# A change to a kernel

A Trainium2 kernel in raw Bass. Each change is traced through the code before it is run; then its result is given, and at the end why.

## The inputs

From the reference program:

~~~python
D_MODEL = 1024
BATCH = 1
SEQ = 256
DEPTH = 2
N_A_LAYERS = (DEPTH + 1) // 2
N_B_LAYERS = DEPTH // 2
DIFF_HEAD_DIM = 64
DIFF_V_DIM = 2 * DIFF_HEAD_DIM
DIFF_HEADS = D_MODEL // DIFF_V_DIM
MOBA_HEAD_DIM = 64
MOBA_HEADS = D_MODEL // MOBA_HEAD_DIM
MOBA_BLOCK = 256
MOBA_TOPK = 3
D_FF = 4 * D_MODEL
REL_BUCKETS = 32
REL_MAX_DIST = 128
REL_HEADS = 2 * DIFF_HEADS
Q_BLOCK = 128
DEEPNORM_ALPHA = (2 * DEPTH) ** 0.25
DEEPNORM_BETA = (8 * DEPTH) ** -0.25
LN_EPS = 1e-5
N_MIXERS = 2
N_HEADS = 16
HEAD_DIM = 64
ATTN_WIDTH = N_HEADS * HEAD_DIM
NSA_KV_GROUPS = 4
NSA_Q_PER_GROUP = N_HEADS // NSA_KV_GROUPS
CMP_BLOCK = 32
CMP_STRIDE = 16
CMP_HIDDEN = 2 * HEAD_DIM
SLC_BLOCK = 64
SLC_TOPK = 16
WINDOW = 512
FORCE_SCORE = 1.0e4
NSA_IN_COLS = ATTN_WIDTH + 6 * NSA_KV_GROUPS * HEAD_DIM + 3 * N_HEADS
FOX_IN_COLS = 3 * ATTN_WIDTH + N_HEADS
FOX_F_BIAS_INIT = 3.0
ROPE_THETA = 10000.0
PEER_HEADS = 8
PEER_N_KEYS = 128
PEER_N_EXPERTS = PEER_N_KEYS * PEER_N_KEYS
def setup_inputs(seed=0):
    out = dict(first_inputs(seed))
    for name, value in second_inputs(seed + 1).items():
        if name != "x":
            out[name + "_2"] = value
    return out
def setup_inputs(seed=0):
    import zlib
    import numpy as np
    out = dict(_drawn_inputs(seed))
    spreads = {}
    factors = {'lam_a': 8.0,
     'subln_a': 8.0,
     'l0_attn_norm_2': 6.565,
     'l0_cmp_pe_k_2': 8.0,
     'l0_cmp_pe_v_2': 8.0,
     'l0_ffn_norm_2': 8.0,
     'l0_peer_wq_2': 3.946,
     'l0_peer_keys_2': 3.954,
     'l0_peer_u_2': 4.386,
     'l0_peer_v_2': 3.958,
     'l1_attn_norm_2': 6.081,
     'l1_f_bias_2': 4.15,
     'l1_ffn_norm_2': 8.0,
     'l1_peer_wq_2': 4.276,
     'l1_peer_keys_2': 4.287,
     'l1_peer_u_2': 4.701,
     'l1_peer_v_2': 4.228,
     'final_norm_2': 2.791}
    for name, (base, spread) in spreads.items():
        noise = np.random.default_rng([zlib.crc32(name.encode()), seed]).standard_normal(out[name].shape)
        drawn = base * np.exp(spread * noise) if base else spread * noise
        out[name] = __import__('jax').numpy.asarray(drawn.astype(out[name].dtype))
    for name, factor in factors.items():
        out[name] = (out[name] * factor).astype(out[name].dtype)
    return out
~~~

## The kernel

This version passes the check below. Parts that the changes do not touch are left out, as marked.

~~~python
from contextlib import ExitStack
import math
import numpy as np
import concourse.bass as bass
from concourse import mybir
F32 = mybir.dt.float32
F32R = mybir.dt.float32r
U32 = mybir.dt.uint32
ALU = mybir.AluOpType
ACT = mybir.ActivationFunctionType
AX = mybir.AxisListType
P = 128
SEQ = 256
TILES = SEQ // P
D = 1024
KT = D // P
D_FF = 4 * D
NC = 512
PANEL = KT * NC
HD = 64
HEADS = 16
PAIRS = HEADS // 2
ALPHA = (2 * 2) ** 0.25
LN_EPS = 1e-5
RMS_EPS = 1e-6
# ... lines 26 to 40 left out
PCOLS = 3 * D
# ... lines 42 to 63 left out
SMALL = {"wgate": KT * 48, "w2k": GROUPS * 2 * HD, "w2v": GROUPS * HD, "pe": 2 * GROUPS * CMP_KT,
         "wf": KT * HEADS}
# ... lines 66 to 90 left out
    cc = np.arange(CW)
# ... lines 92 to 101 left out
    large = exact + (np.log(nf / exact) / math.log(MAX_DIST / exact) * (BUCKETS - exact)).astype(np.int32)
    bucket = np.where(n < exact, n, np.minimum(large, BUCKETS - 1))
    lines = np.zeros((P, 2, LINE), np.float32)
    lines[:BUCKETS, 0] = (bucket[None, :] == np.arange(BUCKETS)[:, None]) & (rel >= 0)[None, :]
    lines[:, 1] = np.where(rel >= 0, 0.0, NEG)
    return c, lines
KIND = ["diff", "block", "selected", "window", "forget"]
VALUES = [2 * D, 2 * D, D + 3 * GROUPS * HD, D + 5 * GROUPS * HD, 2 * D]
GAIN_ROWS = [(0, 2), (2, 2), (4, 2), (6, 2), (8, 1), (9, 1), (10, 1), (11, 1), (12, 1)]
WIDTH = {"in0": 6, "out0": 2, "in1": 6, "out1": 2, "nsa": 5, "nsa_out": 2, "wq0": 4, "fox": 6, "fox_out": 2,
# ... lines 112 to 120 stand in the diff
    s = [("setup", None), ("lines", None)]
    for layer in range(2):
        s += [("turn", "h"), ("dense", f"in{layer}")]
        if layer == 0:
# ... lines 125 to 131 stand in the diff
                           ("place", None), ("placed", None), ("attend", 2), ("attend", 3), ("cmp_max", None),
                           ("cmp_exp", None), ("cmp_norm", None), ("cmp_turn", None), ("cmp_turned", None),
                           ("cmp_out", None), ("cmp_add", None), ("turn", "o"), ("dense", "nsa_out")]
    s += experts(0)
    s += rms_norm(None) + [("turn", "xn"), ("dense", "fox"), ("forget_in", None), ("forget_log", None),
                           ("forget_out", None), ("attend", 4), ("turn", "o"), ("dense", "fox_out")]
    s += experts(1)
    return s + rms_norm(None) + [("store", None)]
SCHEDULE = schedule()
BUSY = {'ln_sums': 3, 'ln_apply': 2, 'rms_sums': 3, 'rms_apply': 2, 'widen': 2, 'placed': 5, 'forget_in': 1, 'forget_log': 1, 'forget_out': 1, 'head_sums': 1, 'head_apply': 3, 'cmp_max': 1, 'cmp_exp': 1, 'cmp_norm': 3, 'turn': 2}
NEXT = [name if kind == "dense" else f"mlp{name}" for (step, _), (kind, name) in zip(SCHEDULE, SCHEDULE[1:])
# ... lines 143 to 151 stand in the diff
          probe=None):
    lines_dram = nc.dram_tensor("bias_lines", (HEADS, P, LINE), F32).ap()
    with ExitStack() as ctx:
        def sb(name, shape, dt=F32):
            return ctx.enter_context(nc.sbuf_tensor(name, shape, dt))
        def sem(name):
            return ctx.enter_context(nc.semaphore(name))
        h = sb("h", [P, TILES, D])
        gain = sb("gain", [P, 2, 2 * D])
        xn = sb("xn", [P, TILES, D])
        o = sb("o", [P, TILES, D])
        cst = sb("cst", [P, C_COLS])
        smallw = sb("smallw", [P, S_COLS_SMALL])
        fb_row = sb("fb_row", [P, HEADS])
        subln_row = sb("subln_row", [P, 2 * HD])
        lam_row = sb("lam_row", [P, 4 * HD])
        stat = sb("stat", [P, 64])
        bstat = sb("bstat", [P, TILES, 2, 6])
        gates = sb("gates", [P, TILES, 3 * HEADS])
        logf8 = sb("logf8", [P, TILES, HEADS])
        zf = sb("zf", [P, 2, TILES, HEADS])
        rb = sb("rb", [BUCKETS, HEADS])
        gate_w = sb("gate_w", [P, TILES, SLOTS])
        experts = sb("experts", [P, TILES, SLOTS], U32)
        zero = sb("zero", [P, P])
# ... lines 177 to 185 left out
        HI_AT = HEADS * S_COLS
# ... lines 187 to 192 left out
        ps = ctx.enter_context(nc.psum_tensor("ps", [P, 8, NC], F32))
# ... lines 194 to 201 left out
        linemask = xn[0:HEADS, 0, LINE:2 * LINE]
        lines = xn[0:HEADS, 1, 0:LINE]
        class Cut:
            def __init__(self, at=0, region=None):
                self.at, self.region = at, Z if region is None else region
            def __call__(self, *dims, dt=None, parts=P):
# ... lines 208 to 213 left out
                if len(dims) > 1:
                    names = "abcde"[:len(dims)]
                    a = a.rearrange(f"p ({' '.join(names)}) -> p {' '.join(names)}",
                                    **{k: v for k, v in zip(names[1:], dims[1:])})
                return a
        z = Cut()
        bias = z(HEADS, S_COLS)
        att_at = z.at
        stage = [z(TILES, 2, P) for _ in range(2)]
        fstage = [z(2, TILES, P) for _ in range(2)]
        qkT = [z(SEQ + CW + SEQ) for _ in range(2)]
        turned_qk = [over(a, [[SEQ + CW, 2], [1, SEQ]]) for a in qkT]
        S = [z(2, S_COLS) for _ in range(2)]
        PT = [z(2, S_COLS) for _ in range(2)]
        otmp = [z(4 * P) for _ in range(2)]
        z = Cut(0)
        cmp_s = z(TILES, HEADS, CW)
# ... lines 231 to 233 left out
        cstage = [z(TILES, P) for _ in range(2)]
        T2 = [z(SEQ) for _ in range(2)]
        blk = [z(CMP_KT, 2, CW) for _ in range(2)]
        hid_act = [z(2 * P, parts=2 * CW) for _ in range(2)]
# ... lines 238 to 241 left out
        rot = [z(2 * GROUPS * HD) for _ in range(2)]
# ... lines 243 to 248 left out
        qs = [z(TILES, 2 * P) for _ in range(2)]
        qT = [z(2, TILES, P) for _ in range(2)]
        ks = [z(2, N_KEYS) for _ in range(2)]
        z = Cut(0, pj[:, 0, 2 * D:])
# ... lines 253 to 259 left out
        z = Cut(0, pj[:, 1, 2 * D:])
# ... lines 261 to 268 left out
        ks1 = scratch[:, 0:2 * N_KEYS].rearrange("p (a b) -> p a b", a=2)
        eq = scratch[:, 0:SLOTS * TOPK].rearrange("p (a b) -> p a b", a=SLOTS)
        z = Cut(0)
        urow = [z(D) for _ in range(RING)]
        vrow = [z(D) for _ in range(RING)]
        diag = [z(P) for _ in range(RING)]
        phase_end = sem("phase_end")
        first_loaded = sem("first_loaded")
        loaded = sem("loaded")
        lines_ready = sem("lines_ready")
        lines_out = sem("lines_out")
        lines_in = sem("lines_in")
        landed = [sem(f"panel_landed{s}") for s in range(2)]
        panel_used = sem("panel_used")
        gain_landed = sem("gain_landed")
        keys_landed = sem("keys_landed")
        out_landed = sem("out_landed")
        line_done = sem("line_done")
        xt_done = sem("xt_done")
# ... lines 288 to 293 stand in the diff
        proj_ready = sem("proj_ready")
        proj_read = sem("proj_read")
        small_done = sem("small_done")
        staged = sem("staged")
        qk_done = sem("qk_done")
        qk_ready = sem("qk_ready")
        s_done = sem("s_done")
        s_read = sem("s_read")
        max_ready = sem("max_ready")
        p_ready = sem("p_ready")
        pt_done = sem("pt_done")
# ... lines 305 to 353 left out
        def _(sp):
# ... lines 355 to 369 left out
        def _(pe):
# ... lines 371 to 376 left out
            def transposed(src, t):
                if NORMED[turns]:
                    pe.wait_ge(normed, TILES * sum(NORMED[:turns]) + t + 1)
                for kt in range(KT):
                    at = (kt % 4) * P
                    last = tr(ps[:, 4 + 2 * t + kt // 4, at:at + P], src[:, t, kt * P:(kt + 1) * P], ident)
                    if kt % 4 == 3:
                        last.then_inc(xt_done, 1)
            def turned(t):
                pe.wait_ge(xt_ready, 2 * TILES * turns + 2 * t + 2)
# ... lines 387 to 393 left out
            def project(first, split, count, done, between):
                def one(i2, u, between=None):
                    slot = (first + u) % 2
                    parts = ring_hi[:, slot, :], ring_lo[:, slot, :]
                    pe.wait_ge(proj_read, i2 * 2 + (2 * (done + u) + 2))
# ... lines 399 to 428 left out
            def attend(call):
# ... lines 430 to 496 left out
            def mlp(layer, between):
                base, first = MLP_CH * layer, FIRST[f"mlp{layer}"]
                def split_step(rel, i, c):
                    pe.wait_ge(lo_ready, i * (2 * CHUNKS) + (CHUNKS * (SPLIT[f"mlp{layer}"] + rel) + c + 1))
# ... lines 501 to 523 left out
                def down(j, rel, i=0, start=False, stop=False):
# ... lines 525 to 527 left out
                    def one(k, t):
                        for n in range(2):
                            at = k * D + n * NC
# ... lines 531 to 622 left out
            def expert_out(tile):
                t = tile % TILES
                banks, any_row = [2 * t, 2 * t + 1], const("upto")
                for c in banks:
                    mm(ps[:, c, :], zero[:, :], any_row, start=True, stop=False)
                with pe.Fori(0, SLOTS // RING) as j:
                    for s in range(RING):
                        pe.wait_ge(v_landed[s], j * 16 + 16 * (tile * (SLOTS // RING) + 1))
                        pe.wait_ge(diag_ready, j * RING + (tile * SLOTS + s + 1))
                        for c in range(2):
                            last = mm(ps[:, banks[c], :], diag[s], vrow[s][:, c * NC:(c + 1) * NC],
                                      start=False, stop=False)
                        last.then_inc(v_used, 1)
# ... lines 636 to 642 stand in the diff
                    turns += 1
                    source = {"h": h, "xn": xn, "o": o}[arg]
                    transposed(source, 0)
                elif step == "dense":
                    project(FIRST[arg], SPLIT[arg], WIDTH[arg], done, lambda t: transposed(source, t))
                    done += WIDTH[arg]
                    if arg == "nsa":
                        narrow(sw("wgate"), 3 * HEADS)
                    if arg == "fox":
                        narrow(sw("wf"), HEADS)
                elif step == "attend":
                    attend(arg)
                elif step == "mlp":
                    mlp(arg, lambda t: transposed(source, t))
# ... lines 657 to 669 left out
                elif step == "keys":
                    key_scores(arg)
                elif step == "experts":
                    for t in range(TILES):
                        expert_out(TILES * arg + t)
                if step in BUSY:
                    for _ in range(BUSY[step]):
                        mm(ps[:, 7, :], zero[:, :], const("upto"), start=True, stop=True)
                if meets:
                    phase()
        @block.scalar
        def _(act):
            phase = Phases(act)
            copy, f = nc.scalar.copy, nc.scalar.activation
            def load_gain(norm):
                row, rows = GAIN_ROWS[norm]
                src = bass.AP(gains.tensor, row * D, [[0, P], [1, rows * D]])
                act.dma_start(gain[:, norm % 2, 0:rows * D], src).then_inc(gain_landed, 16)
            def upper(first, rel, i4=0, steps=range(CHUNKS)):
                slot = (first + rel) % 2
                act.wait_ge(landed[slot], i4 * 8 + 16 * ((first + rel) // 2 + 1))
                for c in steps:
                    copy(ring_hi[:, slot, c * CH:(c + 1) * CH],
                         ring[:, slot, c * CH:(c + 1) * CH]).then_inc(hi_ready, 1)
            def evict_turned(call):
                first = FIRST[NEXT[call]]
                early = CHUNKS if NORMED[call] else 1
                upper(first, 0, steps=range(early))
                for t in range(TILES):
                    for b in range(2):
                        act.wait_ge(xt_done, 2 * TILES * call + 2 * t + b + 1)
# ... lines 701 to 704 left out
            def evict_proj(first, count, done):
                def one(i, u, more=True):
                    for t in range(TILES):
                        if t == 0:
                            apart(act, (proj_ready, i * 2 + (done + u + 1)))
# ... lines 710 to 725 left out
            def attend(call):
# ... lines 727 to 759 left out
            def mlp(layer):
                base, first = MLP_CH * layer, FIRST[f"mlp{layer}"]
# ... lines 762 to 786 left out
            def key_scores(call):
# ... lines 788 to 799 left out
                    for t, to in ((1, over(ks_second[:, at], [[N_KEYS, 2], [1, N_KEYS]])),
                                  (0, ks[u] if early else over(ks_later[:, at], [[N_KEYS, 2], [1, N_KEYS]]))):
                        last = copy(to, over(ps[:, 2 + u, t * N_KEYS:], [[TILES * N_KEYS, 2], [1, N_KEYS]]))
                    last.then_inc(k_sready, 1)
                evict_queries(0, 0)
                for lo, hi in ((0, EARLY[0] // 2), (EARLY[0] // 2, P_HEADS // 2 - 1)):
                    with act.Fori(lo, hi) as i:
                        for u in range(2):
                            evict_queries(i + u, 1 - u)
                            evict_scores(i, u, lo == 0)
                n = P_HEADS // 2 - 1
                evict_queries(n, 1)
# ... lines 812 to 818 stand in the diff
                    act.dma_start(xn[:, 0, 0:2 * LINE], line_consts).then_inc(first_loaded, 16)
                    act.dma_start(lam_row[:, :], bass.AP(lam.tensor, 0, [[0, P], [1, 4 * HD]])).then_inc(first_loaded, 16)
                    act.wait_ge(first_loaded, 16 * 5)
                elif step == "turn":
                    evict_turned(turns)
                    turns += 1
                elif step == "dense":
                    if arg in ("wq0", "wq1"):
                        act.dma_start(keysT.rearrange("p a b -> p (a b)"), keys[int(arg[2])]).then_inc(keys_landed, 16)
                    if arg == "in0":
                        load_gain(0)
                        f(stat[:, 60:62], stat[:, 60:62], ACT.Exp)
                    evict_proj(FIRST[arg], WIDTH[arg], done)
                    done += WIDTH[arg]
                    if arg in ("wq0", "wq1"):
                        act.wait_ge(keys_landed, 16 * (int(arg[2]) + 1))
                elif step == "attend":
# ... lines 836 to 848 stand in the diff
                    with act.Fori(0, 2) as i:
                        for u in range(2):
                            j = i * 2 + u
                            act.wait_ge(c_hturned, j + (AHEAD - 1))
                            act.wait_ge(c_hid, j + (AHEAD + 1))
                            f(hid_act[u], ps[0:2 * CW, 2 + u, 0:2 * P], ACT.Gelu_apprx_tanh).then_inc(c_act, 1)
                elif step == "cmp_exp":
                    f(cmp_s, cmp_s, ACT.Exp)
                elif step == "cmp_turned":
                    copy(cmp_pt, ps[:, 0, :].rearrange("p (a b c) -> p a b c", a=TILES, b=2))
                elif step == "forget_log":
# ... lines 860 to 862 left out
                elif step == "keys":
                    key_scores(arg)
                elif step == "experts":
# ... lines 866 to 870 left out
                    def gate_exps(piece, lo, hi):
                        act.wait_ge(logits_ready, 3 * arg + piece + 1)
                        f(best[:, lo:hi], best[:, lo:hi], ACT.Exp).then_inc(exps_ready, 1)
                    first, second = TILES * arg, TILES * arg + 1
# ... lines 875 to 879 left out
                    gelus(first, ROUTED_AT, groups)
                    gelus(second, 0, groups)
                elif step == "store":
                    act.dma_start(out.rearrange("(t p) d -> p t d", p=P), xn[:, :, :]).then_inc(out_landed, 16)
                    act.wait_ge(out_landed, 16)
                if meets:
                    phase()
        @block.vector
        def _(dve):
            phase = Phases(dve)
# ... lines 890 to 897 stand in the diff
                dve.drain()
                v.tensor_scalar(r, r, -0.5, 1.5, ALU.mult, ALU.add)
                dve.drain()
                v.tensor_tensor(r, r, y, ALU.mult)
                dve.drain()
            def await_block(source, n, t):
                if source == "proj":
                    dve.wait_ge(proj_read, 2 * AHEAD + 2 * (done - 2 + n) + t + 1)
                elif n == 0:
                    dve.wait_ge(down_done, TILES * (mlps - 1) + t + 1)
            def residual_norm_sums(source):
                for x in range(2):
                    for y in range(2):
                        n, t = (x, y) if source == "proj" else (y, x)
                        await_block(source, n, t)
                        a = h[:, t, n * NC:(n + 1) * NC]
                        b = pj[:, t, n * NC:(n + 1) * NC] if source == "proj" else ps[:, 2 * t + n, :]
                        v.scalar_tensor_tensor(out=a, in0=a, scalar=ALPHA, in1=b, op0=ALU.mult, op1=ALU.add)
                        dve.drain()
                        v.bn_stats(bstat[:, t, n, :], a)
                dve.drain()
# ... lines 919 to 925 stand in the diff
                                       op0=ALU.subtract, op1=ALU.mult)
                dve.drain()
                return v.scalar_tensor_tensor(out=h[:, t, :], in0=h[:, t, :], scalar=stat[:, t:t + 1], in1=b,
                                              op0=ALU.mult, op1=ALU.add)
            def rms_sums(source):
                def squares(t):
                    v.tensor_tensor_reduce(out=o[:, t, :], in0=h[:, t, :], in1=h[:, t, :], scale=1.0, scalar=0.0,
                                           op0=ALU.mult, op1=ALU.add, accum_out=stat[:, t:t + 1])
                if source != "proj":
                    for t in range(TILES):
                        squares(t)
                else:
                    for n in range(2):
                        for t in range(TILES):
                            await_block(source, n, t)
                            a = h[:, t, n * NC:(n + 1) * NC]
                            v.tensor_tensor(a, a, pj[:, t, n * NC:(n + 1) * NC], ALU.add)
                            if n == 1:
# ... lines 944 to 950 stand in the diff
            def attend(call):
                base, kind = PAIRS * call, KIND[call]
                def soften(i, u):
                    p = i * 2 + (base + u)
                    apart(dve, (pt_done, p + (AHEAD - 1)), (s_done, p + (AHEAD + 1)))
                    if kind == "selected":
                        v.tensor_copy(over(cmp_s[:, 0, bass.ds(i * 4 + 2 * u, 2), :],
                                           [[HEADS * CW, TILES], [CW, 2], [1, CW]]),
                                      over(ps[:, 2, :], [[CW + P, TILES], [NC, 2], [1, CW]]))
                    if kind in ("diff", "block"):
                        b = bias[:, bass.ds(i * 4 + 2 * u, 2), :]
                    pieces = [(0, 0, S_COLS)] if kind != "selected" else [(0, CW, P), (P, 2 * CW + P, SEQ)]
                    for to, at, w in pieces:
                        last = v.scalar_tensor_tensor(out=S[u][:, :, to:to + w], in0=ps[:, 2:4, at:at + w], scalar=SCALE,
                                                      in1=b[:, :, to:to + w] if kind in ("diff", "block") else
                                                      over(const("causal")[:, to:to + w], [[0, 2], [1, w]]),
                                                      op0=ALU.mult, op1=ALU.add)
# ... lines 968 to 972 left out
                def finish(i, u):
                    p = i * 2 + (base + u)
                    dve.wait_ge(o_done, p + (AHEAD + 1))
                    v.reciprocal(fac[u][:, :], sums[u][:, :])
                    dve.drain()
                    if kind == "diff":
                        v.tensor_scalar(over(fac[u][:, 1:2], [[2, 2]]), over(fac[u][:, 1:2], [[2, 2]]),
                                        stat[:, 62:63], None, ALU.mult)
                        dve.drain()
                    if kind in ("selected", "window"):
                        j = 1 if kind == "selected" else 2
                        g = over(gates[:, 0, bass.ds(i * 4 + (2 * u + j * HEADS), 2)], [[3 * HEADS, TILES], [1, 2]])
                        v.tensor_tensor(over(fac[u][:, :], [[2, 2], [1, 2]]), over(fac[u][:, :], [[2, 2], [1, 2]]), g, ALU.mult)
                        dve.drain()
                    at = i * (2 * P) + u * P
                    if kind == "diff":
                        prod = over(otmp[u], [[2 * P, 2], [P, TILES], [1, P]])
                        v.tensor_tensor(prod, over(ps[:, 6 + u, :], [[2 * P, 2], [P, TILES], [1, P]]),
                                        over(fac[u][:, :], [[1, 2], [2, TILES], [0, P]]), ALU.mult)
                        dve.drain()
                        v.tensor_tensor(o[:, :, bass.ds(at, P)], over(otmp[u], [[P, TILES], [1, P]]),
                                        over(otmp[u][:, 2 * P:4 * P], [[P, TILES], [1, P]]), ALU.add).then_inc(o_read, 1)
                        return
                    own = HD if kind in ("block", "forget") else 0
                    src = over(ps[:, 6 + u, :], [[P, TILES], [2 * P + own, 2], [1, HD]])
                    w = over(fac[u][:, :], [[2, TILES], [1, 2], [0, HD]])
                    dst = over(o[:, 0, bass.ds(at, P)], [[D, TILES], [HD, 2], [1, HD]])
                    if kind == "window":
                        prod = over(otmp[u], [[P, TILES], [HD, 2], [1, HD]])
                        v.tensor_tensor(prod, src, w, ALU.mult)
                        dve.drain()
                        v.tensor_tensor(dst, dst, prod, ALU.add).then_inc(o_read, 1)
                    else:
                        v.tensor_tensor(dst, src, w, ALU.mult).then_inc(o_read, 1)
# ... lines 1007 to 1021 left out
            def mlp(layer):
                base, name = MLP_CH * layer, f"mlp{layer}"
# ... lines 1024 to 1033 left out
            def dense(name, done):
# ... lines 1035 to 1039 left out
                elif name == "nsa":
                    for n in range(WIDTH[name]):
# ... lines 1042 to 1044 left out
                        for t in range(TILES):
                            dve.wait_ge(proj_read, 2 * AHEAD + 2 * (done + n) + t + 1)
# ... lines 1047 to 1064 left out
            def rotate(t, at, heads):
# ... lines 1066 to 1071 left out
                v.tensor_tensor(every(rot[0], HD), every(pj[:, t, at:], HD), same(cos, HD), ALU.mult)
                v.tensor_tensor(every(rot[1], half), every(pj[:, t, at + half:], half), same(sin, half), ALU.mult)
                v.tensor_tensor(every(rot[1][:, half:], half), every(pj[:, t, at:], half), same(sin[:, half:], half),
                                ALU.mult)
                dve.drain()
                v.tensor_tensor(every(pj[:, t, at:], HD), every(rot[0], HD), every(rot[1], HD), ALU.add)
                dve.drain()
            def compress():
                v.tensor_scalar(gates[:, :, :], gates[:, :, :], 1.0, None, ALU.add)
                dve.drain()
                v.reciprocal(gates[:, :, :], gates[:, :, :])
# ... lines 1083 to 1085 left out
                with dve.Fori(0, 2) as i:
                    for g in range(GROUPS):
# ... lines 1088 to 1095 left out
                        v.tensor_tensor(blk[g // 2][:, :, g % 2, 0:N_CMP], over(T2[u], [[2, CMP_KT], [CMP_STRIDE, N_CMP]]),
                                        over(pe_at, [[1, CMP_KT], [0, N_CMP]]), ALU.add).then_inc(c_blk, 1)
# ... lines 1098 to 1102 left out
            def rank_head(head, scores, read=None):
# ... lines 1104 to 1115 left out
                v.tensor_tensor(cd, over(kv, [[1, TOPK], [0, TOPK]]), over(kv[:, 1, :], [[0, TOPK], [1, TOPK]]), ALU.add)
# ... lines 1117 to 1139 left out
            def choose(t, first_head, last_head):
# ... lines 1141 to 1148 left out
                for c in range(2):
# ... lines 1150 to 1153 left out
                    v.tensor_tensor(over(eq_at, four), over(eq_at, four),
                                    over(top_i[:, c, first_head:last_head], [[TOPK, heads], [0, TOPK], [1, TOPK]]),
                                    ALU.mult)
                    dve.drain()
                    v.tensor_reduce(pick[:, c, at], eq_at, AX.X, ALU.add)
                    dve.drain()
                v.scalar_tensor_tensor(out=experts[:, t, at], in0=pick[:, 0, at], scalar=float(N_KEYS),
                                       in1=pick[:, 1, at], op0=ALU.mult, op1=ALU.add).then_inc(routed, 1)
# ... lines 1162 to 1171 left out
            def gate_norm(layer, piece, t, lo, hi):
                dve.wait_ge(exps_ready, 3 * layer + piece + 1)
                v.tensor_reduce(pos_f[:, 0, lo:hi], best[:, lo:hi], AX.X, ALU.add)
                dve.drain()
                v.reciprocal(pos_f[:, 1, lo:hi], pos_f[:, 0, lo:hi])
                dve.drain()
                v.tensor_tensor(over(gate_w[:, t, lo * TOPK:], [[TOPK, hi - lo], [1, TOPK]]), best[:, lo:hi],
                                over(pos_f[:, 1, lo:hi], [[1, hi - lo], [0, TOPK]]), ALU.mult)
                dve.drain()
            def group_in(tile, j):
                t, groups = tile % TILES, SLOTS // RING
                for s in range(RING):
                    dve.wait_ge(u_landed[s], j * 16 + 16 * (tile * groups + 1))
                    v.tensor_tensor_reduce(out=urow[s], in0=urow[s], in1=xn[:, t, :], scale=1.0, scalar=0.0,
                                           op0=ALU.mult, op1=ALU.add, accum_out=hdot[:, s:s + 1]).then_inc(u_used, 1)
                apart(dve, (gelu_ready, j + (tile * groups + 1)))
                v.tensor_tensor(wslot[:, :], hdot[:, :], gate_w[:, t, bass.ds(j * RING, RING)], ALU.mult)
                dve.drain()
                dve.wait_ge(v_used, j * RING + RING * (tile * groups + 2))
                for s in range(RING):
                    v.tensor_scalar(diag[s], ident, wslot[:, s:s + 1], None, ALU.mult).then_inc(diag_ready, 1)
                dve.drain()
            def expert_layer(layer):
# ... lines 1195 to 1208 left out
                with dve.Fori(0, P_HEADS) as j:
                    group_in(first, j + SECOND_AT)
                    rank_stored(ks_second, j)
                choose(1, 0, EARLY[1])
                group_in(first, ROUTED_AT - 2)
                choose(1, EARLY[1], P_HEADS)
                gate_logits(0, P_HEADS)
                group_in(first, ROUTED_AT - 1)
                gate_norm(layer, 2, 1, 0, P_HEADS)
                with dve.Fori(ROUTED_AT, groups) as j:
# ... lines 1219 to 1226 stand in the diff
                        v.memset(stat[:, 0:1], 0.0).then_inc(s, AHEAD)
                        dve.drain()
                    for s, n in ((proj_read, 2 * AHEAD), (u_used, RING), (v_used, 2 * RING)):
                        v.memset(stat[:, 0:1], 0.0).then_inc(s, n)
                        dve.drain()
                elif step == "lines":
                    for k in range(2):
                        a = lam_row[:, 2 * k * HD:(2 * k + 1) * HD]
                        v.tensor_tensor_reduce(out=a, in0=a, in1=lam_row[:, (2 * k + 1) * HD:(2 * k + 2) * HD],
                                               scale=1.0, scalar=0.0, op0=ALU.mult, op1=ALU.add,
                                               accum_out=stat[:, 60 + k:61 + k])
                    dve.wait_ge(line_done, 1)
                    v.tensor_tensor(lines, ps[0:HEADS, 0, 0:LINE], linemask, ALU.add).then_inc(lines_ready, 1)
                elif step == "lambda":
                    v.tensor_tensor(stat[:, 62:63], stat[:, 61:62], stat[:, 60:61], ALU.subtract)
                    dve.drain()
                    v.tensor_scalar(stat[:, 62:63], stat[:, 62:63], -LAM_INIT, None, ALU.add)
                elif step == "attend":
                    attend(arg)
                elif step == "head_sums":
                    sq = pj[:, :, 0:D]
                    v.tensor_tensor(sq, o[:, :, :], o[:, :, :], ALU.mult)
                    dve.drain()
# ... lines 1250 to 1258 stand in the diff
                    v.tensor_tensor(heads, heads, over(stat[:, 0:16], [[1, 16], [0, 2 * HD]]), ALU.mult)
                    dve.drain()
                    v.tensor_tensor(heads, heads, over(subln_row[:, :], [[0, 16], [1, 2 * HD]]), ALU.mult)
                elif step == "turn":
                    lower_turned(turns, (lambda t: norm_apply(norm, t)) if NORMED[turns] else None)
                    turns += 1
                elif step == "dense":
                    dense(arg, done)
                    done += WIDTH[arg]
                elif step == "ln_sums":
# ... lines 1269 to 1279 stand in the diff
                    mlp(arg)
                    mlps += 1
                elif step == "compress":
                    compress()
                elif step == "widen":
                    for g in range(GROUPS):
                        v.tensor_copy(hv[:, g, :].rearrange("p (a b) -> p a b", a=8),
                                      over(hidT[:, GROUPS + g, :], [[0, 8], [1, CW]]))
                elif step == "placed":
                    v.tensor_copy(kcT, ps[:, 0, 0:GROUPS * CW].rearrange("p (a b) -> p a b", a=GROUPS))
                    for g in range(GROUPS):
                        c, k = g // 2, (g % 2) * PER_GROUP
                        v.tensor_tensor(bd[:, c, k:k + PER_GROUP, :],
                                        over(ps[:, 1, g * HD:(g + 1) * HD], [[0, PER_GROUP], [1, HD]]),
                                        over(const("bdmask")[:, k:k + PER_GROUP], [[1, PER_GROUP], [0, HD]]), ALU.mult)
                elif step == "cmp_max":
                    for t in range(TILES):
                        a = cmp_s[:, t]
                        v.scalar_tensor_tensor(out=a, in0=a, scalar=SCALE,
                                               in1=over(const("cbias")[:, t * CW:(t + 1) * CW], [[0, HEADS], [1, CW]]),
                                               op0=ALU.mult, op1=ALU.add)
# ... lines 1301 to 1303 left out
                    v.tensor_tensor(cmp_s, cmp_s, over(zf[:, 0], [[HEADS, TILES], [1, HEADS], [0, CW]]), ALU.subtract)
                elif step == "cmp_norm":
                    for t in range(TILES):
                        a = cmp_s[:, t]
                        v.tensor_tensor(a, a, over(const("cmask")[:, t * CW:(t + 1) * CW], [[0, HEADS], [1, CW]]), ALU.mult)
                    dve.drain()
                    v.tensor_reduce(zf[:, 0], cmp_s, AX.X, ALU.add)
# ... lines 1311 to 1313 left out
                    v.reciprocal(zf[:, 1], zf[:, 0])
                    dve.drain()
                    v.tensor_tensor(zf[:, 0], zf[:, 1], gates[:, :, 0:HEADS], ALU.mult)
                    dve.drain()
                    v.tensor_tensor(cmp_s, cmp_s, over(zf[:, 0], [[HEADS, TILES], [1, HEADS], [0, CW]]), ALU.mult)
                elif step == "cmp_add":
                    for t in range(TILES):
                        for c in range(2):
                            a = o[:, t, c * NC:(c + 1) * NC]
                            v.tensor_tensor(a, ps[:, 4 + 2 * t + c, :], a, ALU.add)
                elif step == "forget_in":
                    v.tensor_tensor(zf[:, 0], ps[:, 4:6, 0:HEADS], over(fb_row[:, :], [[0, TILES], [1, HEADS]]), ALU.add)
                    dve.drain()
                    v.tensor_scalar(zf[:, 1], zf[:, 0], -1.0, None, ALU.mult)
                    dve.drain()
                    v.tensor_tensor(zf[:, 1], zf[:, 0], zf[:, 1], ALU.max)
                elif step == "forget_out":
                    v.tensor_scalar(zf[:, 0], zf[:, 0], 0.0, None, ALU.min)
                    dve.drain()
                    v.tensor_tensor(zf[:, 0], zf[:, 1], zf[:, 0], ALU.subtract)
                    dve.drain()
                    v.tensor_scalar(logf8[:, :, :], zf[:, 0], 1.0 / SCALE, None, ALU.mult)
                elif step == "keys":
                    rank_first(arg)
                elif step == "experts":
                    expert_layer(arg)
# ... lines 1340 to 1345 stand in the diff
        def _(pool):
            phase = Phases(pool)
            g = nc.gpsimd
            def stage_pairs(call):
                base, kind = PAIRS * call, KIND[call]
                with pool.Fori(0, PAIRS // 2) as i:
                    for u in range(2):
                        p = i * 2 + (base + u)
                        apart(pool, (s_done, p + (AHEAD - 1)))
                        if kind == "forget":
                            g.tensor_copy(fstage[u], over(logf8[:, 0, bass.ds(i * 4 + 2 * u, 2)],
                                                          [[1, 2], [HEADS, TILES], [0, P]]))
# ... lines 1358 to 1360 left out
                        if kind in ("selected", "window"):
                            at = i * HD + (D + (2 if kind == "selected" else 4) * GROUPS * HD)
                            last = g.tensor_copy(over(stage[u][:, 0, 1, :], [[2 * P, TILES], [HD, 2], [1, HD]]),
                                                 over(pj[:, 0, bass.ds(at, HD)], [[PCOLS, TILES], [0, 2], [1, HD]]))
                        else:
                            last = g.tensor_copy(stage[u][:, :, 1, :], pj[:, :, bass.ds(i * (2 * P) + (D + u * P), P)])
                        last.then_inc(staged, 1)
            def gather(tile):
                t, groups = tile % TILES, SLOTS // RING
                tu, tv = (u0, v0) if tile < TILES else (u1, v1)
                def pair(i):
                    for b in range(2):
# ... lines 1373 to 1377 left out
                        for table, rows, used, there, first in ((tu, urow, u_used, u_landed, 1),
                                                                (tv, vrow, v_used, v_landed, RING + 1)):
                            for s in range(RING):
                                apart(pool, (used, n * RING + (s + first)))
                                g.indirect_dma_start(out=rows[s], out_offset=None, in_=table,
                                                     in_offset=bass.IndirectOffsetOnAxis(ap=idx[b][:, s:s + 1], axis=0))\
                                    .then_inc(there[s], 16)
                middle = EARLY[t] * PER_HEAD // 2
                pool.wait_ge(routed, 2 * tile + 1)
                with pool.Fori(0, middle) as i:
                    pair(i)
# ... lines 1389 to 1396 stand in the diff
                        pool.wait_ge(landed[slot], 16)
                    pool.wait_ge(lines_ready, 1)
                    pool.dma_start(lines_dram, over(lines, [[0, P], [1, LINE]])).then_inc(lines_out, 16)
                    pool.wait_ge(lines_out, 16)
                    later = bass.AP(lines_dram.tensor, P - 1, [[LINE - 1, P], [P * LINE, HEADS], [1, SEQ]])
                    early = bass.AP(lines_dram.tensor, 2 * P - 1, [[LINE - 1, P], [P * LINE, HEADS], [1, P]])
                    pool.dma_start(bias[:, :, P:S_COLS], later).then_inc(lines_in, 16)
                    pool.dma_start(bias[:, :, 0:P], early).then_inc(lines_in, 16)
                    pool.dma_start(smallw[:, :], small).then_inc(loaded, 16)
                    for dst, src, n in ((subln_row, subln, 2 * HD), (fb_row, fbias, HEADS)):
                        pool.dma_start(dst[:, :], bass.AP(src.tensor, 0, [[0, P], [1, n]])).then_inc(loaded, 16)
# ... lines 1408 to 1411 left out
                elif step == "compress":
                    with pool.Fori(0, 2) as i:
                        for k in range(GROUPS):
# ... lines 1415 to 1417 left out
                            g.tensor_copy(over(cstage[u], [[P, TILES], [HD, 2], [1, HD]]),
                                          over(pj[:, 0, bass.ds(i * (GROUPS * HD) + (D + k * HD), HD)],
                                               [[PCOLS, TILES], [0, 2], [1, HD]])).then_inc(c_staged, 1)
                elif step == "keys":
                    base = P_HEADS * arg
# ... lines 1423 to 1427 left out
                elif step == "experts":
                    for t in range(TILES):
                        gather(TILES * arg + t)
                if meets:
                    phase()
def kernel(**inputs):
# ... lines 1434 to 1436 left out
    def panels_of(w, step=NC):
        r, c = w.shape
        return w.reshape(r // P, P, c // step, step).transpose(2, 1, 0, 3).reshape(c // step, P, -1)
    def down_of(w):
        return w.reshape(MLP_CH, 4, P, D).transpose(0, 2, 1, 3).reshape(MLP_CH, P, -1)
# ... lines 1442 to 1456 left out
    wide = D + 6 * GROUPS * HD
# ... lines 1458 to 1460 left out
    parts += [panels_of(fox[:, :3 * D]), panels_of(a["l1_w_out_2"]), panels_of(a["l1_peer_wq_2"])]
# ... lines 1462 to 1468 left out
    small = np.concatenate([
        panels_of(nsa[:, wide:], 3 * HEADS)[0], np.stack([w2k, w2k], 2).reshape(P, -1),
        a["l0_cmp_w2_v_2"].transpose(1, 0, 2).reshape(P, -1), pe_of(a["l0_cmp_pe_k_2"]), pe_of(a["l0_cmp_pe_v_2"]),
        panels_of(fox[:, 3 * D:], HEADS)[0]], 1)
# ... lines 1473 to 1475 left out
    arrays = {
        "x": a["x"].reshape(SEQ, D), "panels": panels, "gains": gains, "consts": consts,
# ... lines 1478 to 1485 left out
    args["out"] = nc.dram_tensor("out", (SEQ, D), F32, kind="ExternalOutput").ap()
    build(nc, **args)
    r = run_bass_kernel_spmd(nc, [arrays], core_ids=[0])
    return r.results[0]["out"].reshape(1, SEQ, D)
~~~

## The check

Each version is built for the chip and then run in the instruction-level simulator with its race detector on. The run must end, and the outputs must be finite and agree with the reference within bounds. A version can fail by a data race, a semaphore race, a deadlock, NaN or inf, wrong values, a read of memory that it has not written, or a refusal by the build. The simulator fills memory that was never written with NaN and refuses most reads of bytes that still belong to an earlier tile.

## Change 1, to the kernel above

~~~diff
--- before.py
+++ after.py
@@ -112,9 +112,9 @@
          "wq1": 4}
 def schedule():
     def layer_norm(source):
-        return [("ln_sums", source), ("roots", TILES), ("ln_apply", None)]
+        return [("ln_sums", source), ("ln_apply", None)]
     def rms_norm(source):
-        return [("rms_sums", source), ("roots", TILES), ("rms_apply", None)]
+        return [("rms_sums", source), ("rms_apply", None)]
     def experts(layer):
         return rms_norm("proj") + [("turn", "xn"), ("dense", f"wq{layer}"), ("keys", layer), ("experts", layer),
                                    ("fold", None)]
@@ -125,7 +125,7 @@
             s += [("lambda", None)]
         s += [("attend", layer)]
         if layer == 0:
-            s += [("head_sums", None), ("roots", 16), ("head_apply", None)]
+            s += [("head_sums", None), ("head_apply", None)]
         s += [("turn", "o"), ("dense", f"out{layer}")] + layer_norm("proj")
         s += [("turn", "h"), ("mlp", layer)] + layer_norm("mlp")
     s += rms_norm(None) + [("turn", "xn"), ("dense", "nsa"), ("gates", None), ("compress", None), ("widen", None),
@@ -143,9 +143,11 @@
         if step == "turn"]
 NORMED = [before.endswith("_apply") and before != "head_apply"
           for (before, _), (step, _) in zip(SCHEDULE, SCHEDULE[1:]) if step == "turn"]
-MEETS = [step != "turn" and not (step in ("ln_apply", "rms_apply") and after == "turn")
-         and not (step in ("dense", "mlp") and after in ("ln_sums", "rms_sums"))
-         for (step, _), (after, _) in zip(SCHEDULE, SCHEDULE[1:] + [("", None)])]
+FOLLOWS = [step for step, _ in SCHEDULE[1:]] + [""]
+MEETS = [not (step in ("turn", "fold", "ln_sums", "rms_sums", "head_sums")
+              or (step in ("ln_apply", "rms_apply") and after in ("turn", "rms_sums"))
+              or (step in ("dense", "mlp") and after in ("ln_sums", "rms_sums")))
+         for (step, _), after in zip(SCHEDULE, FOLLOWS)]
 def over(base, dims):
     return bass.AP(base.tensor, base.offset, [list(base.ap[0])] + [list(d) for d in dims])
 def build(nc, x, panels, gains, consts, line_consts, rel_bias, lam, subln, small, fbias, keys, u0, v0, u1, v1, out,
@@ -288,6 +290,8 @@
         xt_hi = sem("xt_hi")
         xt_ready = sem("xt_ready")
         normed = sem("normed")
+        squares_ready = sem("squares_ready")
+        root_ready = sem("root_ready")
         hi_ready = sem("hi_ready")
         lo_ready = sem("lo_ready")
         hidt_hi = sem("hidt_hi")
@@ -636,7 +640,7 @@
                 for c in banks:
                     mm(ps[:, c, :], zero[:, :], any_row, start=False, stop=True)
             done, turns = 0, -1
-            for meets, (step, arg) in zip(MEETS, SCHEDULE):
+            for (step, arg), meets, follows in zip(SCHEDULE, MEETS, FOLLOWS):
                 if step == "lines":
                     mm(ps[0:HEADS, 0, 0:LINE], rb[:, :], onehot, start=True, stop=True).then_inc(line_done, 1)
                 elif step == "turn":
@@ -812,7 +816,7 @@
                 for u in range(2):
                     evict_scores(n, u, False)
             turns, norms, done = 0, 0, 0
-            for meets, (step, arg) in zip(MEETS, SCHEDULE):
+            for (step, arg), meets, follows in zip(SCHEDULE, MEETS, FOLLOWS):
                 if step == "setup":
                     act.dma_start(cst[:, :], consts).then_inc(first_loaded, 16)
                     act.dma_start(rb[:, :], rel_bias).then_inc(first_loaded, 16)
@@ -836,13 +840,10 @@
                     attend(arg)
                 elif step == "mlp":
                     mlp(arg)
-                elif step == "roots":
-                    f(stat[:, 0:arg], stat[:, 16:16 + arg], ACT.Sqrt)
-                    if arg == TILES:
-                        norms += 1
-                        act.wait_ge(gain_landed, 16 * norms)
-                        if norms < len(GAIN_ROWS):
-                            load_gain(norms)
+                elif step in ("ln_sums", "rms_sums"):
+                    norms += 1
+                    if norms < len(GAIN_ROWS):
+                        load_gain(norms)
                 elif step == "gates":
                     f(gates[:, :, :], ps[:, 4:6, 0:3 * HEADS], ACT.Exp, scale=-1.0)
                 elif step == "compress":
@@ -890,8 +891,7 @@
             v = nc.vector
             def inverse_roots(n):
                 r, x, y = (stat[:, k:k + n] for k in (0, 16, 32))
-                v.reciprocal(y, r)
-                dve.drain()
+                dve.wait_ge(root_ready, roots + 1)
                 v.tensor_tensor(r, y, y, ALU.mult)
                 dve.drain()
                 v.tensor_tensor(r, r, x, ALU.mult)
@@ -919,7 +919,8 @@
                 for t in range(TILES):
                     v.bn_aggr(stat[:, 48 + 2 * t:50 + 2 * t], bstat[:, t, :, :].rearrange("p a b -> p (a b)"))
                 dve.drain()
-                v.tensor_scalar(stat[:, 16:18], over(stat[:, 49:50], [[2, 2]]), LN_EPS, None, ALU.add)
+                v.tensor_scalar(stat[:, 16:18], over(stat[:, 49:50], [[2, 2]]), LN_EPS, None, ALU.add)\
+                    .then_inc(squares_ready, 1)
             def layer_norm_apply(norm, t):
                 g, b = (gain[:, norm % 2, k * D:(k + 1) * D] for k in range(2))
                 v.scalar_tensor_tensor(out=h[:, t, :], in0=h[:, t, :], scalar=stat[:, 48 + 2 * t:49 + 2 * t], in1=g,
@@ -944,7 +945,8 @@
                                 dve.drain()
                                 squares(t)
                 dve.drain()
-                v.tensor_scalar(stat[:, 16:18], stat[:, 0:2], 1.0 / D, RMS_EPS, ALU.mult, ALU.add)
+                v.tensor_scalar(stat[:, 16:18], stat[:, 0:2], 1.0 / D, RMS_EPS, ALU.mult, ALU.add)\
+                    .then_inc(squares_ready, 1)
             def rms_apply(norm, t):
                 return v.scalar_tensor_tensor(out=xn[:, t, :], in0=h[:, t, :], scalar=stat[:, t:t + 1],
                                               in1=gain[:, norm % 2, 0:D], op0=ALU.mult, op1=ALU.mult)
@@ -1219,8 +1221,8 @@
                     group_in(first, j)
                 with dve.Fori(0, groups) as j:
                     group_in(second, j)
-            norms, turns, done, mlps = 0, 0, 0, 0
-            for meets, (step, arg) in zip(MEETS, SCHEDULE):
+            norms, turns, done, mlps, roots = 0, 0, 0, 0, 0
+            for (step, arg), meets, follows in zip(SCHEDULE, MEETS, FOLLOWS):
                 if step == "setup":
                     v.memset(zero[:, :], 0.0)
                     for s in PRIMED:
@@ -1250,9 +1252,11 @@
                     v.tensor_reduce(over(stat[:, 0:16], [[8, TILES], [1, 8]]),
                                     over(pj[:, 0, :], [[PCOLS, TILES], [2 * HD, 8], [1, 2 * HD]]), AX.X, ALU.add)
                     dve.drain()
-                    v.tensor_scalar(stat[:, 16:32], stat[:, 0:16], 1.0 / (2 * HD), LN_EPS, ALU.mult, ALU.add)
+                    v.tensor_scalar(stat[:, 16:32], stat[:, 0:16], 1.0 / (2 * HD), LN_EPS, ALU.mult, ALU.add)\
+                    .then_inc(squares_ready, 1)
                 elif step == "head_apply":
                     inverse_roots(16)
+                    roots += 1
                     v.tensor_scalar(stat[:, 0:16], stat[:, 0:16], 1.0 - LAM_INIT, None, ALU.mult)
                     dve.drain()
                     heads = over(o[:, 0, :], [[2 * HD, 16], [1, 2 * HD]])
@@ -1269,11 +1273,14 @@
                     residual_norm_sums(arg)
                 elif step in ("ln_apply", "rms_apply"):
                     inverse_roots(TILES)
+                    roots += 1
+                    dve.wait_ge(gain_landed, 16 * (norms + 1))
                     norm_apply, norm = (layer_norm_apply if step == "ln_apply" else rms_apply), norms
                     norms += 1
-                    if meets:
+                    if follows != "turn":
                         for t in range(TILES):
                             norm_apply(norm, t)
+                        dve.drain()
                 elif step == "rms_sums":
                     rms_sums(arg)
                 elif step == "mlp":
@@ -1340,6 +1347,7 @@
                 elif step == "fold":
                     v.tensor_tensor(over(h[:, :, :], [[NC, 2 * TILES], [1, NC]]), ps[:, 0:2 * TILES, :],
                                     over(h[:, :, :], [[NC, 2 * TILES], [1, NC]]), ALU.add)
+                    dve.drain()
                 if meets:
                     phase()
         @block.gpsimd
@@ -1389,8 +1397,14 @@
                 pool.wait_ge(routed, 2 * tile + 2)
                 with pool.Fori(middle, groups // 2) as i:
                     pair(i)
-            for meets, (step, arg) in zip(MEETS, SCHEDULE):
-                if step == "attend":
+            roots = 0
+            for (step, arg), meets, follows in zip(SCHEDULE, MEETS, FOLLOWS):
+                if step in ("ln_sums", "rms_sums", "head_sums"):
+                    n = HEADS if step == "head_sums" else TILES
+                    roots += 1
+                    pool.wait_ge(squares_ready, roots)
+                    g.tensor_scalar(stat[:, 32:32 + n], stat[:, 16:16 + n], -0.5, None, ALU.pow).then_inc(root_ready, 1)
+                elif step == "attend":
                     stage_pairs(arg)
                 elif step == "dense" and arg == "in0":
                     for slot in range(2):
~~~

### Trace

1. The diff, hunk by hunk.
- `schedule()`: the three `("roots", …)` entries go.
- `MEETS`: "fold", "ln_sums", "rms_sums" and "head_sums" no longer meet, nor does an apply step followed by "rms_sums". `FOLLOWS` is new.
- Semaphores `squares_ready` and `root_ready` are new.
- The PE loop header changes only.
- Activation: the Sqrt and `act.wait_ge(gain_landed, 16 * norms)` go. `load_gain(norms)` moves to the sums steps and writes `gain[:, norm % 2, …]`.
- Vector: `inverse_roots` waits on `root_ready` instead of computing a reciprocal. The sums increment `squares_ready`; the apply steps wait on `gain_landed`; drains follow the norm and the fold.
- Pool: a `pow` step reads `stat[:, 16:16+n]` and writes `stat[:, 32:32+n]`.

2. The root handoff. Vector ends its sums with `.then_inc(squares_ready, 1)`. Pool runs `pool.wait_ge(squares_ready, roots)` with roots = 1, 2, 3, and so on, and increments `root_ready` on the `pow`. Vector waits for `root_ready, roots + 1` with roots counted from 0. The first trip is head_sums: n = `HEADS` = 16, columns 16..31 in and 32..47 out, wait values 1 and 1. The next is ln_sums: n = 2, values 2 and 2. There are nine gain norms plus one head norm, so the last pair is 10 and 10. Each sums step is followed by exactly one apply step, so no count is skipped.

3. Can Pool overwrite `y` while Vector still reads an older root? Vector's earlier reads of `y` are followed by `dve.drain()` before the next sums can increment `squares_ready`. Can Vector rewrite columns 16.. under Pool's read? Vector cannot pass `inverse_roots` before the Pool increment, which is attached to the instruction itself. All columns are in SBUF, which Pool can access. `inverse_roots` uses y as the estimate of x to the power -0.5, and the `pow` supplies it. This handoff is ordered.

4. The missing meeting at fold. Vector reads banks 0..3 and then drains. PE runs on into `BUSY` matmuls, which write only bank 7, and then `transposed`, which waits on `normed` and writes banks 4..7. Could PE's next dense overwrite banks 0..3 before the fold has read them? It needs the turned operand: `turned` waits for `xt_ready`, and the turn's source needs the norm that Vector applies after fold. That closes the overlap for the turned operand; the bank choice inside `project` is in left-out lines.

5. The missing meeting at head_sums. The squares go to `pj[:, :, 0:D]`, after the meeting at attend. Vector alone continues to head_apply on `o`, and head_apply still meets because only ln_apply and rms_apply are exempted before "turn". PE's transpose of `o` therefore follows that meeting.

6. The gain slots. Norms in schedule order are 0 ln proj, 1 ln mlp, 2 ln proj, 3 ln mlp, 4 rms before nsa, 5 experts(0), 6 before fox, 7 experts(1), 8 final. `load_gain(0)` goes out in dense in0. At the sums step of norm k, Activation issues `load_gain(k + 1)` into slot (k+1) % 2, the slot that norm k-1 reads. First trip: k = 0 loads 1 into slot 1, which has no earlier reader. k = 1 loads 2 into slot 0, read by norm 0. Between them lie turn and mlp, where Activation waits on `xt_done`; PE's transposes wait on `normed`, so norm 0 has read its gain for each row block first. This trip closes.

7. Is that true of every neighbouring pair? Norms 3 and 4 adjoin: `layer_norm("mlp")` of layer 1 is followed at once by `rms_norm(None)`. The steps are mlp, ln_sums, ln_apply, rms_sums, rms_apply. MEETS is false at mlp because its follower is ln_sums, false at ln_sums, false at ln_apply because its follower is "rms_sums", and false at rms_sums. rms_apply also precedes turn and does not meet.

8. Activation through those steps: after its part of mlp, ln_sums gives norms = 4 and `load_gain(4)` into slot 0. ln_apply has no Activation branch. rms_sums gives norms = 5 and `load_gain(5)`: `GAIN_ROWS[5]` = (9, 1), so the DMA writes `gain[:, 1, 0:D]`, 4096 bytes per partition. No wait stands between these issues or ahead of them in the sums branch.

9. Vector at the same place: `residual_norm_sums("mlp")` waits for `down_done`, handles four blocks, hands off to Pool, then waits `gain_landed` for 16 * 4 = 64 and runs `layer_norm_apply(3, t)`. That reads `gain[:, 3 % 2, 0:D]` as g, the bytes load 5 writes. Could Activation's mlp work order it after this read? It cannot: Vector reads g after the mlp and after its own sums, while Activation passes mlp without anything that follows norm 3's apply. The removed meetings were what held load 5 back. The Vector read and the DMA write are unordered, and Activation will normally be ahead, so norm 3 may even use norm 5's gain.

10. The wait on `gain_landed`. The old Activation wait on 16 * norms before each load is gone. Loads 3, 4 and 5 may share the semaphore in flight. The Trainium skill's DMA page states that two DMAs in flight on one semaphore can fill each other's count, so 64 need not mean that load 3 landed. The same holds at norm 0: load 1 is issued with no wait on load 0, and Vector waits for 16. Whether `phase()` waits for an outstanding DMA is in left-out lines. This is a second, semaphore-side weakness, reached earlier if it is counted.

11. The other slot reuses. k = 2 loads 3 into slot 1, read by norm 1; turn, dense and attend lie between with meetings. k = 3 loads 4 into slot 0, read by norm 2; turn and mlp lie between, as at k = 1. k = 5 loads 6 into slot 0, read by norm 4; nsa steps lie between. k = 6 loads 7 into slot 1, read by norm 5; the experts step still meets before fold. k = 7 loads 8 into slot 0, read by norm 6, with fox steps between. Only 3 against 5 is open.

12. Weighing. The root exchange and the fold are ordered as far as the printed lines show. The gain slot is not: load 5 into slot 1 and norm 3's read of slot 1 have no edge on any schedule. The shared count on `gain_landed` is a rival, but old loads have long stretches to land before the next issue. Wrong gains would follow from the same overwrite. The forecast is a data race on `gain[:, 1, 0:D]`.

Verdict before the run: it fails with a data race (chance of passing: 6 in 100).

### Result

The version was refused by the build.

~~~text
AssertionError: tensor_scalar on nc.gpsimd: op0=pow and op1=bypass must each be one of bypass, add, subtract, mult, max, min, is_equal, is_gt, is_ge, is_le, is_lt, the Pool engine's TENSOR_SCALAR op set (neuron-cc: NCC_IXCG966 "Instruction engine check failed (Pool)"; a bit-vector op pair is a Vector-engine-only form there, NCC_IBIR766). not_equal and the bit-vector ops run on nc.vector.tensor_scalar; divide, pow, mod and abs_max on neither engine's tensor_scalar
  line 1501, in kernel: build(nc, **args)
  line 1353, in build: @block.gpsimd
  line 1406, in _: g.tensor_scalar(stat[:, 32:32 + n], stat[:, 16:16 + n], -0.5, None, ALU.pow).then_inc(root_ready, 1)
~~~

## Trying a fix

The message refuses `op0=pow` (`op1=bypass` is listed as allowed) in Pool's new `g.tensor_scalar(stat[:, 32:32 + n], …, ALU.pow)`, reached at line 1406, and adds that neither engine's `tensor_scalar` has `pow`; moving it to Vector cures nothing. `inverse_roots` needs an estimate of x to the power -0.5 in `y`. Activation's `Sqrt` with Vector's `reciprocal` supplies it, and the semaphore handoff can stay without a roots step or its meetings. Activation also issues the gain loads, so its wait on `squares_ready` places `load_gain(5)` after norm 3's read of slot 1, step 9's race. The wait on `gain_landed` for 16 * norms, removed by the change, must return before the next load, so that a later load's increments cannot fill an earlier count.

~~~diff
--- before.py
+++ after.py
@@ -816,5 +816,5 @@
                 for u in range(2):
                     evict_scores(n, u, False)
-            turns, norms, done = 0, 0, 0
+            turns, norms, done, roots = 0, 0, 0, 0
             for (step, arg), meets, follows in zip(SCHEDULE, MEETS, FOLLOWS):
                 if step == "setup":
@@ -841,8 +841,14 @@
                 elif step == "mlp":
                     mlp(arg)
-                elif step in ("ln_sums", "rms_sums"):
-                    norms += 1
-                    if norms < len(GAIN_ROWS):
-                        load_gain(norms)
+                elif step in ("ln_sums", "rms_sums", "head_sums"):
+                    n = HEADS if step == "head_sums" else TILES
+                    roots += 1
+                    act.wait_ge(squares_ready, roots)
+                    f(stat[:, 0:n], stat[:, 16:16 + n], ACT.Sqrt).then_inc(root_ready, 1)
+                    if step != "head_sums":
+                        norms += 1
+                        act.wait_ge(gain_landed, 16 * norms)
+                        if norms < len(GAIN_ROWS):
+                            load_gain(norms)
                 elif step == "gates":
                     f(gates[:, :, :], ps[:, 4:6, 0:3 * HEADS], ACT.Exp, scale=-1.0)
@@ -893,4 +899,6 @@
                 r, x, y = (stat[:, k:k + n] for k in (0, 16, 32))
                 dve.wait_ge(root_ready, roots + 1)
+                v.reciprocal(y, r)
+                dve.drain()
                 v.tensor_tensor(r, y, y, ALU.mult)
                 dve.drain()
@@ -1398,12 +1406,6 @@
                 with pool.Fori(middle, groups // 2) as i:
                     pair(i)
-            roots = 0
             for (step, arg), meets, follows in zip(SCHEDULE, MEETS, FOLLOWS):
-                if step in ("ln_sums", "rms_sums", "head_sums"):
-                    n = HEADS if step == "head_sums" else TILES
-                    roots += 1
-                    pool.wait_ge(squares_ready, roots)
-                    g.tensor_scalar(stat[:, 32:32 + n], stat[:, 16:16 + n], -0.5, None, ALU.pow).then_inc(root_ready, 1)
-                elif step == "attend":
+                if step == "attend":
                     stage_pairs(arg)
                 elif step == "dense" and arg == "in0":
~~~

No Pool `pow` remains. Ten sums steps give counts 1 to 10 on both root semaphores, and each Sqrt finishes before `inverse_roots` reads it. Every gain load now follows the previous landing and the other slot's last read. Activation waited for the sums at this point before the change too, so a deadlock is unlikely. The remaining risk is a left-out SP or `Phases` line that relied on a removed meeting; a pass is likelier than not. Chance of passing: 77 in 100.

The patched version passed the check.

The run confirms that the build accepts the patched version and that it passes the check; it was not run on a chip. The patch cures the refusal but gives up Pool's root. No run tested the gain waits alone. "must return" is too strong: a semaphore per gain slot could also separate the counts. "Every gain load now follows the previous landing" excepts `load_gain(0)`, which has none.

## Why change 1 failed

An operation has to belong to the set that its engine accepts for that instruction; memory access and order cannot make up for one outside it. The set comes from the build's message. Before the change the root was an activation Sqrt followed by a Vector reciprocal, so Pool was never asked for it. The refusal comes while Pool's block is emitted, before any race could be examined.

On a chip. The build refuses this version, so no program exists and nothing reaches a chip.

The trace in hindsight. Step 3 went wrong. Its false clause is "the `pow` supplies it": the step checked memory and order, and took for granted that Pool's tensor_scalar has `pow`. In the printed code this operation was new to Pool; Pool's other printed compute instructions are copies. That should have raised the question of a refusal, which comes before any race.

Steps 7 to 9 and 12 forecast a race on `gain[:, 1, 0:D]`. No run of the failing version tested it. In the patched version Activation's wait on `squares_ready` for the rms_sums stands before `load_gain(5)`, and Vector increments that semaphore only after norm 3's apply and its drain.

Step 10's shared count on `gain_landed` is likewise untested. There the next load's increments follow neither Vector's wait nor the landing that the wait counts. Step 12 set it aside because "old loads have long stretches to land before the next issue"; that is false for load 4, since by step 8 Activation issues load 5 with no wait after it. The patched version waits for that landing on Activation before it issues the next load.

To carry over. When a change moves arithmetic to another engine, check the operation itself against the set that the engine accepts for that instruction before tracing any order. An ALU name such as `pow` existing in the library does not show that Pool's tensor_scalar takes it.
